# A change to a kernel

A Trainium2 kernel in raw Bass. Each change is traced through the code before it is run; then its result is given, and at the end why.

## The inputs

From the reference program:

~~~python
D_MODEL = 1024
BATCH = 1
SEQ = 256
DEPTH = 2
DEC_BATCH = 8
DEC_SEQ = 16
PAST_LEN = 128
CHUNK = 64
Q_BLOCK = 128
EPS = 1e-6
N_MOD = 6
POOL_GROUPS = 4
POOL_GDIM = 64
POOL_WIDTH = POOL_GROUPS * POOL_GDIM
POOL_WINDOWS = (2, 4, 8, 16)
POOL_HIST = max(POOL_WINDOWS) - 1
GMLP_GROUPS = 4
GMLP_GDIM = 64
GMLP_WIDTH = GMLP_GROUPS * GMLP_GDIM
GMLP_CHUNK = 128
ATT_HEADS = 4
ATT_QK_DIM = 64
ATT_V_DIM = 128
ATT_QK_WIDTH = ATT_HEADS * 2 * ATT_QK_DIM
ATT_WIDTH = ATT_HEADS * ATT_V_DIM
MIX_WIDTH = POOL_WIDTH + GMLP_WIDTH + ATT_WIDTH
IN_WIDTH = POOL_WIDTH + 2 * GMLP_WIDTH + 2 * ATT_QK_WIDTH + ATT_WIDTH
SPLIT_POINTS = (POOL_WIDTH, POOL_WIDTH + GMLP_WIDTH, POOL_WIDTH + 2 * GMLP_WIDTH,
                POOL_WIDTH + 2 * GMLP_WIDTH + ATT_QK_WIDTH,
                POOL_WIDTH + 2 * GMLP_WIDTH + 2 * ATT_QK_WIDTH)
REL_BUCKETS = 32
REL_MAX_DIST = 128
PEER_HEADS = 8
PEER_NKEYS = 128
PEER_EXPERTS = PEER_NKEYS * PEER_NKEYS
PEER_HALF = 128
PEER_TOPK = 16
def setup_inputs(seed: int = 0) -> dict:
    key = jax.random.key(seed)
    ks = jax.random.split(key, 32)
    f32 = jnp.float32
    D = D_MODEL
    def nrm(k, shape, s):
        return jax.random.normal(k, shape, f32) * s
    return {
        'x_prompt': nrm(ks[0], (BATCH, SEQ, D), 1.0),
        'x_sample': nrm(ks[1], (DEC_BATCH, DEC_SEQ, D), 1.0),
        'c_prompt': nrm(ks[2], (BATCH, D), 1.0),
        'c_sample': nrm(ks[3], (DEC_BATCH, D), 1.0),
        'cache_k': nrm(ks[4], (DEPTH, DEC_BATCH, PAST_LEN, ATT_HEADS, 2 * ATT_QK_DIM), 1.0),
        'cache_v': nrm(ks[5], (DEPTH, DEC_BATCH, PAST_LEN, ATT_HEADS, ATT_V_DIM), 1.0),
        'state_pool': nrm(ks[6], (DEPTH, DEC_BATCH, POOL_HIST, POOL_WIDTH), 1.0),
        'rel_bias': nrm(ks[7], (REL_BUCKETS, ATT_HEADS), 0.2),
        'w_ada': nrm(ks[8], (DEPTH, D, N_MOD * D), 0.5 * D ** -0.5),
        'b_ada': nrm(ks[9], (DEPTH, N_MOD * D), 0.02),
        'g_norm': 1.0 + nrm(ks[10], (DEPTH, 2, D), 0.05),
        'w_in': nrm(ks[11], (DEPTH, D, IN_WIDTH), D ** -0.5),
        'w_out': nrm(ks[12], (DEPTH, MIX_WIDTH, D), MIX_WIDTH ** -0.5),
        'w_pool': nrm(ks[13], (DEPTH, POOL_GROUPS, POOL_GDIM, POOL_GDIM), POOL_GDIM ** -0.5),
        's_pool': 1.0 + nrm(ks[14], (DEPTH, POOL_WIDTH), 0.1),
        'g_gv': 1.0 + nrm(ks[15], (DEPTH, GMLP_WIDTH), 0.05),
        'w_s': nrm(ks[16], (DEPTH, GMLP_GROUPS, GMLP_CHUNK, GMLP_CHUNK), GMLP_CHUNK ** -0.5),
        'b_s': 1.0 + nrm(ks[17], (DEPTH, GMLP_GROUPS, GMLP_CHUNK), 0.1),
        'g_qk': 1.0 + nrm(ks[18], (DEPTH, 2, ATT_QK_DIM), 0.05),
        'lam_vecs': nrm(ks[19], (DEPTH, 4, ATT_QK_DIM), 0.1),
        'g_sub': 1.0 + nrm(ks[20], (DEPTH, ATT_WIDTH), 0.05),
        'w_pq': nrm(ks[21], (DEPTH, D, PEER_HEADS * PEER_QDIM), D ** -0.5),
        'sub_keys': nrm(ks[22], (DEPTH, PEER_HEADS, 2, PEER_NKEYS, PEER_HALF), PEER_HALF ** -0.5),
        'u_tab': nrm(ks[23], (DEPTH, PEER_EXPERTS, D), D ** -0.5),
        'v_tab': nrm(ks[24], (DEPTH, PEER_EXPERTS, D), PEER_HEADS ** -0.5),
    }
def setup_inputs(seed=0):
    import zlib
    import numpy as np
    out = dict(_drawn_inputs(seed))
    spreads = {}
    factors = {'s_pool': 2.756, 'lam_vecs': 5.106, 'g_sub': 4.292, 'b_s': 3.014}
    for name, (base, spread) in spreads.items():
        noise = np.random.default_rng([zlib.crc32(name.encode()), seed]).standard_normal(out[name].shape)
        drawn = base * np.exp(spread * noise) if base else spread * noise
        out[name] = __import__('jax').numpy.asarray(drawn.astype(out[name].dtype))
    for name, factor in factors.items():
        out[name] = (out[name] * factor).astype(out[name].dtype)
    return out
~~~

## The kernel

This version passes the check below. Parts that the changes do not touch are left out, as marked.

~~~python
import math
from contextlib import ExitStack
import numpy as np
import concourse.bass as bass
from concourse import mybir
F32 = mybir.dt.float32
BF16 = mybir.dt.bfloat16
U32 = mybir.dt.uint32
ALU = mybir.AluOpType
ACT = mybir.ActivationFunctionType
AX = mybir.AxisListType
DEPTH, D, P = 2, 1024, 128
SEQ, NB, NS, PAST = 256, 8, 16, 128
# ... lines 14 to 17 left out
SEG = HIST + NS
NMOD = 6
C9 = 1 + NB
H = 4
CHUNK = 64
PH, TOPK, NKEY = 8, 16, 128
NEG = -1e30
BUCKETS = 32
DIST = 512
UNITS = 2 * DEPTH
WIDE = (P, SEQ)
NT = tuple(WIDE[n % 2] // P for n in range(UNITS))
T0 = tuple(sum(NT[:n]) for n in range(UNITS + 1))
TILES = T0[UNITS]
PARTS_OF = (2,) + (1,) * (TILES - 1)
EP0 = tuple(sum(PARTS_OF[:t]) for t in range(TILES + 1))
LINE = (NB * SEG, HIST + SEQ)
C_ID, C_ONE, C_BLK, C_MP, C_MS, C_IOTA, C_SEL, C_CNT = 0, 128, 256, 384, 512, 640, 768, 804
C_EPS = C_CNT + 2 * SEQ + 2
C_N = C_EPS + 1
# ... lines 38 to 49 left out
WSLOT = KD * P + NKEY
NWR = 4
MAPS = H * P + 2 * 64
ROUNDS = (((0, 4, 3, 5), (4, 8, 7, 9)), ((0, 2, 1, 3), (2, 4, 3, 5), (4, 6, 5, 7), (6, 8, 7, 9)))
R0 = tuple(sum(len(ROUNDS[m % 2]) for m in range(n)) for n in range(UNITS + 1))
TURNS = (2, 1, 2)
TR0 = tuple(sum(TURNS[m % 3] for m in range(t)) for t in range(TILES + 1))
LBANK = (5, 6, 4)
TBANK = ((4, 6), (4,), (6, 4))
PVBANK = (5, 5, 6)
OUTS = tuple(4 * n for n in range(UNITS + 1))
NR = 18
QUAD = 32
NFULL = 4 * 16
NCAND = NFULL + 12 * 4
NBATCH = P // 4
LAG = 16
HEAD = 104
def rows(kind, t, a, b):
# ... lines 69 to 105 stand in the diff
ADA_N = ADA_G * KD
ADA_W = 4 * 512
ADA_SP = 6
ADA_BUF = 7
ADA_LATE = (38, 39)
# ... lines 111 to 118 left out
ADA_TURN = [sum(ADA_SLOT[y] == ADA_SLOT[x] for y in range(ADA_SP, x + 1)) for x in range(ADA_N)]
FLIP_AT = {11 + f: (f,) for f in range(6)}
def build(nc, a, o):
    ctx = ExitStack()
    with ctx:
        here = [(nc.sbuf_base + 63) // 64 * 64]
        def at(name, shape, off, dt=F32):
            return nc.alloc_sbuf_tensor_at(name, [P] + shape, dt, offset=off)
# ... lines 127 to 129 left out
        def own(name, shape, dt=F32):
            return at(name, shape, room(int(np.prod(shape)) * (2 if dt == BF16 else 4)), dt)
        cst = own("cst", [C_N])
        par = [own(f"par{l}", [Q_N]) for l in range(DEPTH)]
        xg = [own(f"x{g}", [KD, WIDE[g]]) for g in range(2)]
        hg = [own(f"h{g}", [KD, WIDE[g]]) for g in range(2)]
        mods = [own(f"mods{l}", [NMOD * KD, C9]) for l in range(DEPTH)]
        keys = (2 * P, P, 2 * P)
        bias = [own(f"bias{k}", [H, keys[k]]) for k in range(3)]
        zaE = [own(f"zaE{g}", [2, LINE[g]]) for g in range(2)]
        lam = own("lam", [4 + 128])
        st = own("st", [160])
        resid = own("resid", [P])
        iob = own("iob", [TOPK], BF16)
        eU = [own(f"eU{s}", [P], U32) for s in range(3)]
        eV = [own(f"eV{s}", [P], U32) for s in range(3)]
        adot = [own(f"adot{s}", [P]) for s in range(3)]
        gate = [own(f"gate{s}", [P]) for s in range(3)]
        eF = own("eF", [P])
        cT = own("cT", [KD, 32])
# ... lines 150 to 155 stand in the diff
        X1, X2 = W + 16384, W + 24576
        qkT = [at(f"qkT{g}", [2 * H, WIDE[g]], W) for g in range(2)]
        vtok = [at(f"vtok{g}", [g + 1, 512], W + 8192) for g in range(2)]
        zv = [at(f"zv{g}", [g + 1, 256], W + (10240, 12288)[g]) for g in range(2)]
        zuT = [at(f"zuT{g}", [2, WIDE[g]], W + (11264, 14336)[g]) for g in range(2)]
# ... lines 161 to 193 left out
        half = [PH // 2, TOPK]
# ... lines 195 to 209 left out
        ysb = [hg[g][:].rearrange("p k n -> p (k n)")[:, 0:D] for g in range(2)]
        assert here[0] <= nc.sbuf_usable_end, (here[0], nc.sbuf_usable_end)
        ps = ctx.enter_context(nc.psum_tensor("ps", [P, 8, 512], F32))
        line_d = nc.dram_tensor("bias_line", (H, DIST), F32, kind="Internal").ap()
        def sem(name):
            return ctx.enter_context(nc.semaphore(name))
        def sems(name, n):
            return [sem(f"{name}{s}") for s in range(n)]
        ld_first, ld_const, ld_x, ld_hist, ld_bias, st_line, st_out = (sem(n) for n in ("ld_first", "ld_const", "ld_x", "ld_hist", "ld_bias", "st_line", "st_out"))
        ld_ada, ld_adp, ld_w, ld_r = sems("ld_ada", ADA_SP), sems("ld_adp", ADA_BUF), sems("ld_w", NWR), sems("ld_r", NR)
        silu_done, adm_pe, adm_ev, ada_tr, mods_done = (sem(n) for n in ("silu_done", "adm_pe", "adm_ev", "ada_tr", "mods_done"))
        flip_pe, flip_ev, line_pe, line_ev, bias_init, bias_done = (
            sem(n) for n in ("flip_pe", "flip_ev", "line_pe", "line_ev", "bias_init", "bias_done"))
        dve_chain = sem("dve_chain")
        sq_done, ss_pe, ms_done, rt_done, h_done, x_done = (
            sem(n) for n in ("sq_done", "ss_pe", "ms_done", "rt_done", "h_done", "x_done"))
        z_pe, z_ev = sem("z_pe"), sem("z_ev")
        qksq, qkss, qkms, qkrt, qk_done = (sem(n) for n in ("qksq", "qkss", "qkms", "qkrt", "qk_done"))
        pool_d, pool_pe, pool_ev = sem("pool_d"), sem("pool_pe"), sem("pool_ev")
        ws_done, vms_done, vrt_done, vn_done, gm_pe, gm_done = (
            sem(n) for n in ("ws_done", "vms_done", "vrt_done", "vn_done", "gm_pe", "gm_done"))
        lamdot, lamexp, qpad_done, apad_zero = sem("lamdot"), sem("lamexp"), sem("qpad_done"), sem("apad_zero")
        hist_zero, hist_in, hist_out, xn_done = (sem(n) for n in ("hist_zero", "hist_in", "hist_out", "xn_done"))
        lg_pe, mk_done, mx_done, exp_done, a_done, tr_pe, tr_ev, pv_pe = (
            sem(n) for n in ("lg_pe", "mk_done", "mx_done", "exp_done", "a_done", "tr_pe", "tr_ev", "pv_pe"))
        past_pe, past_ev, vln_done = sem("past_pe"), sem("past_ev"), sem("vln_done")
        osq, oss, oms, ort, o_done, wo_pe = (sem(n) for n in ("osq", "oss", "oms", "ort", "o_done", "wo_pe"))
        q2_pe, q2_ev, sc_pe, sc_ev = sem("q2_pe"), sem("q2_ev"), sem("sc_pe"), sem("sc_ev")
        tvs_done, texp_done, eu_done, ef_pe, ev_done, sel_done = (
# ... lines 239 to 245 stand in the diff
            def step(ins, s):
                ins.then_inc(s, 1)
                count[s.name] = count.get(s.name, 0) + 1
                eng.wait_ge(s, count[s.name])
            return step
        hist_s = [zaE[0][:, c, :].rearrange("p (b s) -> p b s", b=NB) for c in range(2)]
        def streams(x):
            return x.rearrange("p (b s) -> p b s", b=NB)
        def chunk(n, kind, i):
            return wring[W_AT[n, kind, i] % NWR]
# ... lines 256 to 261 stand in the diff
            elif kind == "maps":
                eng.wait_ge(gm_pe, n + 1)
            elif kind == "ck":
                eng.wait_ge(lg_pe, 4 * T0[n + 1])
            elif kind == "cv":
                eng.wait_ge(past_pe, n // 2 + 1)
            elif kind == "out":
                eng.wait_ge(wo_pe, KD * n + i + 1)
            else:
                eng.wait_ge(sc_pe, 2 * PH * n + i + 1)
        @block.sync
        def _(sp):
            sp.dma_start(cT[:], a["cT"]).then_inc(ld_first, 16)
            sp.dma_start(cst[:], a["cst"]).then_inc(ld_first, 16)
# ... lines 276 to 289 left out
            def load_w(n, kind, i):
# ... lines 291 to 294 left out
                src = {"z": "win", "maps": "maps", "ck": "ckT", "cv": "cv", "out": "wout", "pq": "wpq"}[kind]
                src = a[src][n // 2, n % 2] if kind == "maps" else a[src][n // 2, i]
                sp.dma_start(dst[:, 0:src.shape[-1]], src).then_inc(ld_w[w % NWR], 16)
# ... lines 298 to 311 left out
            for n in range(UNITS):
# ... lines 313 to 318 left out
                if n == 1:
                    sp.wait_ge(o_done, T0[2])
                    sp.dma_start(hin[:], a["spT"][1]).then_inc(ld_hist, 16)
            for g in range(2):
                sp.wait_ge(y_add, T0[UNITS - 1 + g])
# ... lines 324 to 326 left out
        def _(g):
            g.memset(brev[0][:, :, P:2 * P], NEG).then_inc(bias_init, 1)
            def toeplitz(k, q0, nq, k0, nk, first):
                src = bass.AP(line_d.tensor, DIST // 2 + first - (nq - 1), [[1, nq], [DIST, H], [1, nk]])
                g.dma_start(brev[k][q0:q0 + nq, :, k0:k0 + nk], src).then_inc(ld_bias, 16)
# ... lines 332 to 343 left out
                    g.wait_ge(adm_pe, ADA_PREV[x] + 1)
                g.dma_start(wada[ADA_SLOT[x]][:], a["wada"][x // KD, x % KD]).then_inc(ld_adp[ADA_SLOT[x]], 16)
            g.wait_ge(flip_pe, 6)
            g.wait_ge(adm_pe, ADA_N)
            for p, (kind, n) in enumerate(ORDER):
# ... lines 349 to 369 stand in the diff
            def copy(dst, src, **k):
                return act.activation(dst, src, ACT.Copy, **k)
            def rsqrt(dst, src, size, taken):
                step(act.activation(dst, src, ACT.Ln, bias=cst[:, C_EPS:C_EPS + 1], scale=1.0 / size), taken)
                return act.activation(dst, dst, ACT.Exp, scale=-0.5)
# ... lines 375 to 378 left out
            step(copy(line[0:H, :], ps[0:H, 7, :]), line_ev)
            act.dma_start(line_d, line[0:H, :]).then_inc(st_line, 16)
            def ada_copy(x):
# ... lines 382 to 384 left out
                act.wait_ge(adm_pe, x + 1)
                if m >= 2:
                    act.wait_ge(ada_tr, m - 1)
                copy(mpart[m % 2][:], ps[:, 2 + m % 2, :]).then_inc(adm_ev, 1)
            ada_copy(KD - 1)
# ... lines 390 to 395 stand in the diff
                        gelu(GELU_AT[p])
                    if p in WT_AT:
                        diagonals(WT_AT[p])
                at_[0] = max(at_[0], to)
            def tick(n, k):
                gathers(tick_at(n, k))
                if n == 0:
                    for x in ADA_AT.get(k, ()):
# ... lines 404 to 407 left out
            def clear():
                act.wait_ge(hist_zero, 1)
                act.wait_ge(sel_done, 1)
                copy(Wd[:].rearrange("p q m -> p (q m)"), zaE[1][:, 0, 0:1].broadcast_to([P, P * QUAD])).then_inc(wd_zero, 1)
            def gelu(t):
                act.wait_ge(u_dot, (t + 1) * P)
# ... lines 414 to 433 stand in the diff
                if n and w == 0:
                    act.wait_ge(h_done, 4 * n)
                rsqrt(rs[:, 0:WIDE[g]], ps[:, 6, 0:WIDE[g]], D, ms_done).then_inc(rt_done, 1)
                if g:
                    m = mods[l]
                    for k in range(KD):
                        act.wait_ge(xn_done, 4 * l + 2 * w + k // 4 + 1)
                        ins = act.activation(hg[1][:, k, :], hg[1][:, k, :], ACT.Identity, bias=m[:, 3 * w * KD + k, 0:1], scale=m[:, (3 * w + 1) * KD + k, 0:1])
                        if k % 4 == 3:
                            ins.then_inc(h_done, 1)
            def front(n):
                g, l = n % 2, n // 2
                N, x, h = WIDE[g], xg[g], hg[g]
                tiles = range(T0[n], T0[n + 1])
                if n != 1:
                    tick(n, T_NORM)
                if n > 1:
                    act.wait_ge(sel_done, T0[n])
                if l:
                    act.wait_ge(y_add, T0[n - 1])
# ... lines 454 to 509 left out
                for c in range(2):
                    scale = par[l][:, Q_SP + c:Q_SP + c + 1]
                    src = ps[:, 6, c * SEQ:c * SEQ + SEQ]
                    if g == 0:
                        src = ps[:, 6, c * SEQ:c * SEQ + NB * SEG].rearrange("p (b s) -> p b s", b=NB)[:, :, 0:NS]
# ... lines 515 to 528 left out
                for i, t in enumerate(tiles):
                    tick(n, T_TURN + i)
                    k = t % 3
                    if k == 0:
                        act.wait_ge(apad_zero, l + 1)
                        for b in range(2):
                            act.wait_ge(tr_pe, TR0[t] + b + 1)
                            hs = slice(2 * b, 2 * b + 2)
                            src = ps[:, TBANK[0][b], :].rearrange("p (h k q) -> p h k q", h=2, k=2)
# ... lines 538 to 540 left out
                            copy(aT[:, hs, 1, :], src[:, :, 1, :]).then_inc(tr_ev, 1)
                        act.wait_ge(past_pe, l + 1)
                        copy(o_past[:], ps[:, 4, :]).then_inc(past_ev, 1)
                    elif k == 1:
                        act.wait_ge(tr_pe, TR0[t] + 1)
                        copy(aT[:, :, 0, :], ps[:, 4, :].rearrange("p (h q) -> p h q", h=H)).then_inc(tr_ev, 1)
                    else:
                        for b in range(2):
# ... lines 549 to 551 left out
                            copy(aT[:, 2 * b:2 * b + 2].rearrange("p h k q -> p (h k q)"), ps[:, TBANK[2][b], :]).then_inc(tr_ev, 1)
# ... lines 553 to 569 left out
                def scores_out(u):
                    act.wait_ge(sc_pe, 2 * PH * n + u + 1)
                    for i in range(NT[n]):
                        ins = copy(picking(n)[0][i][:, u, :], ps[:, 6, i * P:(i + 1) * P])
                    ins.then_inc(sc_ev, 1)
                for u in range(2 * PH):
# ... lines 576 to 579 left out
                    copy(q2[u % 2][n == 0][:, 0:N], ps[:, 4 + u % 2, 0:N]).then_inc(q2_ev, 1)
# ... lines 581 to 586 left out
                    if n == 0 and u in ADA_PQ:
                        ada_copy(ADA_PQ[u])
                scores_out(2 * PH - 1)
                if n:
                    for i, t in enumerate(tiles):
# ... lines 592 to 605 stand in the diff
            front(2)
            gathers(RES_OF[2] + 1)
            front(3)
            gathers(END + 1)
        @block.vector
        def _(dve):
            step = counted(dve)
            chain = dve_chain
            tt, ts, stt, red = nc.vector.tensor_tensor, nc.vector.tensor_scalar, nc.vector.scalar_tensor_tensor, nc.vector.tensor_reduce
            recip = nc.vector.reciprocal
            dve.wait_ge(ld_first, 16 * 4)
            step(nc.vector.tensor_copy(iob[:], cst[:, C_IOTA:C_IOTA + TOPK]), chain)
            step(nc.vector.memset(zaE[1][:, :, 0:HIST], 0.0), hist_zero)
            def modulation(m):
# ... lines 620 to 622 left out
                src = ps[:, 7, 0:4 * 4 * C9].rearrange("p (c q e) -> p q c e", c=4, q=4)
                for i in range(2):
# ... lines 625 to 628 left out
                    ins = tt(dst, src[:, 2 * i:2 * i + 2], bada, ALU.add)
                    if j % 3 == 1:
                        step(ins, chain)
                        gn = par[l][:, Q_GN + j // 3 * KD:Q_GN + (j // 3 + 1) * KD].unsqueeze(2).broadcast_to([P, KD, C9])
                        ins = stt(mods[l][:, rows_, :], mods[l][:, rows_, :], 1.0, gn, ALU.add, ALU.mult)
                    step(ins, mods_done)
            modulation(0)
            def bias_part(f):
                k, half = f // 2, f % 2
                dve.wait_ge(flip_pe, f + 1)
                step(nc.vector.tensor_copy(bias[k][:, 2 * half:2 * half + 2, :].rearrange("p h k -> p (h k)"), ps[:, 7, 0:2 * keys[k]]), flip_ev)
                if f == 5:
                    nc.vector.memset(bias[1][0:CHUNK, :, CHUNK:P], NEG)
                    step(nc.vector.memset(bias[2][0:CHUNK, :, P + CHUNK:2 * P], NEG), bias_done)
            at_ = [0]
            def gathers(to):
# ... lines 645 to 654 stand in the diff
                if n == 0:
                    if k in SPREAD_AT:
                        modulation(SPREAD_AT[k])
                    for f in FLIP_AT.get(k, ()):
                        bias_part(f)
            def dot(p):
                n = ORDER[p][1]
# ... lines 662 to 672 stand in the diff
                m = mods[t // 3]
                row = 5 * KD
                x = xg[int(t % 3 > 0)]
# ... lines 676 to 682 stand in the diff
                y = ysb[0].rearrange("p (k b s) -> p k b s", k=KD, b=NB)
                src = ps[:, 2:4, :].rearrange("p v (k b s) -> p (v k) b s", k=4, b=NB)
                step(tt(y, src, m[:, row:row + KD, 1:C9].unsqueeze(3).broadcast_to([P, KD, NB, NS]), ALU.mult), chain)
                step(tt(x[:].rearrange("p k n -> p (k n)"), x[:].rearrange("p k n -> p (k n)"), ysb[0], ALU.add), y_add)
            def spread(m, g, row, k0, k1):
                if g:
                    return m[:, row + k0:row + k1, 0:1].broadcast_to([P, k1 - k0, SEQ])
                return m[:, row + k0:row + k1, 1:C9].unsqueeze(3).broadcast_to([P, k1 - k0, NB, NS])
            def prompt_norm(n, w):
# ... lines 692 to 695 left out
                for k in (0, 4):
                    tt(hg[1][:, k:k + 4, :], xg[1][:, k:k + 4, :], r.unsqueeze(1).broadcast_to([P, 4, SEQ]), ALU.mult).then_inc(xn_done, 1)
            def front(n):
                g, l = n % 2, n // 2
                N, x, h = WIDE[g], xg[g], hg[g]
                tiles = range(T0[n], T0[n + 1])
# ... lines 702 to 793 left out
                def gmlp():
                    dve.wait_ge(gm_pe, n + 1)
                    reps, wide = ((NB, NS), (2, P))[g]
                    for c in range(2):
                        bs = pl[:, Q_BS + c * P:Q_BS + c * P + wide].unsqueeze(1).broadcast_to([P, reps, wide])
                        src = ps[:, 4, c * N:(c + 1) * N].rearrange("p (n i) -> p n i", n=reps)
# ... lines 800 to 802 left out
                for i, t in enumerate(tiles):
# ... lines 804 to 810 left out
                    for e in range(4):
                        dve.wait_ge(lg_pe, 4 * t + e + 1)
                        src = ps[:, LBANK[(4 * i + e) % 3], 0:2 * keys[k]].rearrange("p (h k) -> p h k", h=2)
# ... lines 814 to 833 left out
                row = 2 * KD
                for c in range(KD):
                    tick(n, T_OUT + c)
                    dve.wait_ge(wo_pe, KD * n + c + 1)
                    src = ps[:, 4 + c % 2, 0:N]
# ... lines 839 to 888 left out
            def experts(n, i, t, part):
                l = n // 2
                size = PH // PARTS_OF[t]
                hs = slice(part * size, (part + 1) * size)
                js = slice(part * 2 * size, (part + 1) * 2 * size)
                ks = slice(part * size * TOPK, (part + 1) * size * TOPK)
# ... lines 895 to 928 left out
                step(tt(tv[:, hs], tv[:, hs], top.unsqueeze(2).broadcast_to([P, size, TOPK]), ALU.subtract), tvs_done)
                lo = slice(0, size)
                ts(ta[:, lo], ti[:, hs], 4, None, ALU.logical_shift_right)
                ts(tb[:, lo], ti[:, hs], 2, None, ALU.logical_shift_right)
                step(nc.vector.tensor_copy(tif[:, lo], ti[:, hs]), chain)
                ts(taf[:, lo], ta[:, lo], 1.0, None, ALU.mult)
                step(ts(tbf[:, lo], tb[:, lo], 1.0, -12.0, ALU.mult, ALU.add), chain)
                ts(below[:, lo], tif[:, lo], float(NFULL), None, ALU.is_ge)
                step(tt(taf[:, lo], taf[:, lo], tbf[:, lo], ALU.max), chain)
                step(stt(tif[:, lo], taf[:, lo], -16.0, tif[:, lo], ALU.mult, ALU.add), chain)
                step(ts(tbf[:, lo], taf[:, lo], 12.0, -48.0, ALU.mult, ALU.add), chain)
                step(tt(tbf[:, lo], tbf[:, lo], below[:, lo], ALU.mult), chain)
                step(tt(tbf[:, lo], tbf[:, lo], tif[:, lo], ALU.add), chain)
                sh = sif[:, js].rearrange("p (h j) k -> p h j k", j=2)
                io = iob[:].unsqueeze(1).broadcast_to([P, wide, TOPK])
                e4 = eq[:, 0:size]
                e3 = e4.rearrange("p h a b -> p (h a) b")
                for j, pos in enumerate((taf, tbf)):
                    if j:
                        between(7)
# ... lines 949 to 958 stand in the diff
                step(red(top, tv[:, hs], AX.X, ALU.add), chain)
                step(recip(top, top), chain)
                ins = tt(gate[t % 3][:, ks].rearrange("p (h k) -> p h k", h=size), tv[:, hs], top.unsqueeze(2).broadcast_to([P, size, TOPK]), ALU.mult)
                step(ins, sel_done if part + 1 == PARTS_OF[t] else chain)
            front(0)
            front(1)
            gathers(RES_OF[0] + 1)
            front(2)
            gathers(RES_OF[2] + 1)
            front(3)
            gathers(END + 1)
        @block.tensor
        def _(pe):
            mm = nc.tensor.matmul
            idn = cst[:, C_ID:C_ID + P]
            ones = cst[:, C_ONE:C_ONE + P]
            blk = cst[:, C_BLK:C_BLK + P]
            sel = cst[:, C_SEL:C_SEL + 4 * C9]
            pe.wait_ge(ld_first, 16 * 4)
            mm(ps[0:H, 7, :], relb[0:BUCKETS, :], oneh[0:BUCKETS, :], start=True, stop=True).then_inc(line_pe, 1)
# ... lines 979 to 991 left out
            def spread(m):
# ... lines 993 to 998 left out
                for c in range(4):
                    ins = mm(ps[:, 7, c * 4 * C9:(c + 1) * 4 * C9], mpart[m % 2][:, c * P:(c + 1) * P], sel, start=True, stop=True)
# ... lines 1001 to 1004 left out
            def turn_bias(f):
                k, half = f // 2, f % 2
# ... lines 1007 to 1009 left out
                if f:
                    pe.wait_ge(flip_ev, f)
                src = brev[k][:, 2 * half:2 * half + 2, :].rearrange("p h k -> p (h k)")
                mm(ps[:, 7, 0:2 * keys[k]], flip[:, int(k == 0), :], src, start=True, stop=True).then_inc(flip_pe, 1)
            at_ = [0]
# ... lines 1015 to 1025 stand in the diff
                at_[0] = max(at_[0], to)
            def tick(n, k):
                gathers(tick_at(n, k))
                if n == 0:
                    if k in SPREAD_AT:
                        spread(SPREAD_AT[k])
                    for x in ADA_AT.get(k, ()):
                        product(x)
                    for f in FLIP_AT.get(k, ()):
                        turn_bias(f)
            def tokens(t):
                if t:
                    pe.wait_ge(u_dot, t * P)
                g = int(t % 3 > 0)
                cols = slice((t % 3 - 1) * P * g, (t % 3 - 1) * P * g + P)
                for k in range(KD):
                    ins = nc.tensor.transpose(ps[:, k // 4, k % 4 * P:(k % 4 + 1) * P], hg[g][:, k, cols], idn)
                ins.then_inc(htok_pe, 1)
            def turn_indices(t):
                pe.wait_ge(eu_done, EP0[t + 1])
                if t == 0:
                    pe.wait_ge(mods_done, DEPTH * NMOD)
                if turned[0]:
                    pe.wait_ge(ev_done, turned[0])
                if turned[1]:
                    pe.wait_ge(wd_done, turned[1])
# ... lines 1052 to 1081 stand in the diff
                N, h = WIDE[g], hg[g]
                tiles = range(T0[n], T0[n + 1])
                def square_sum(k):
                    ins = mm(ps[:, 6, 0:N], ones, sq[g][:, k, :], start=(k == 0), stop=(k == KD - 1))
                    if k == KD - 1:
                        ins.then_inc(ss_pe, 1)
                def weight(kind, i, k):
                    return chunk(n, kind, i)[:, k * P:(k + 1) * P]
# ... lines 1090 to 1096 left out
                for u in range(ZN):
                    tick(n, T_Z + u)
                    if n == 1 and u == 5:
                        turn_indices(0)
# ... lines 1101 to 1143 left out
                def logits(i, t):
                    k = t % 3
                    for e in range(4):
# ... lines 1147 to 1154 left out
                        else:
                            pe.wait_ge(mk_done, 4 * T0[n] + f - 2)
                        j, pair = e // 2, e % 2
# ... lines 1158 to 1180 left out
                def turn(i, t):
                    k = t % 3
                    pe.wait_ge(a_done, t + 1)
                    pe.wait_ge(mk_done, 4 * T0[n + 1])
# ... lines 1185 to 1220 left out
                for i, t in enumerate(tiles):
# ... lines 1222 to 1225 left out
                    mm(ps[:, 4, :], ones, o_sq[t % 3][:], start=True, stop=True).then_inc(oss, 1)
                for c in range(KD):
                    tick(n, T_OUT + c)
                    if c == 0:
                        pe.wait_ge(oms, T0[n + 1])
# ... lines 1231 to 1233 left out
                    for k in range(KD):
                        if c == 0 and k == 4:
                            pe.wait_ge(o_done, T0[n + 1])
# ... lines 1237 to 1253 left out
                for u in range(2 * PH):
# ... lines 1255 to 1258 left out
                    for k in range(KD):
                        if u == 0:
                            pe.wait_ge(h_done, 4 * n + 2 + k // 4 + 1)
                        ins = mm(ps[:, 4 + u % 2, 0:N], weight("pq", u, k), h[:, k, :], start=(k == 0), stop=(k == KD - 1))
# ... lines 1263 to 1267 left out
                    if n == 0 and u == 3:
                        tokens(0)
                scores(2 * PH - 1)
                if n == 0:
                    spread(ADA_G - 1)
                if n:
# ... lines 1274 to 1280 stand in the diff
            front(2)
            gathers(RES_OF[2] + 1)
            front(3)
            gathers(END + 1)
def buckets():
    r = np.arange(-DIST // 2, DIST // 2)
    n = np.abs(r)
    large = np.minimum(15, 8 + np.floor(2 * np.log2(np.maximum(n, 8) / 8) + 1e-9).astype(int))
    bucket = np.where(r > 0, 16, 0) + np.where(n < 8, n, large)
    return (bucket[None, :] == np.arange(BUCKETS)[:, None]).astype(np.float32)
def constants():
    c = np.zeros((P, C_N), np.float32)
    i = np.arange(P)
    c[:, C_ID:C_ID + P] = np.eye(P)
# ... lines 1295 to 1299 left out
    q = np.arange(4 * C9)
# ... lines 1301 to 1311 left out
    return np.stack([f128, f16], axis=1).astype(np.float32)
def kernel(x_prompt, x_sample, c_prompt, c_sample, cache_k, cache_v, state_pool, rel_bias, w_ada, b_ada,
# ... lines 1314 to 1317 left out
    A = np.asarray
    con = np.ascontiguousarray
# ... lines 1320 to 1323 left out
    small = [
# ... lines 1325 to 1327 left out
        np.tile(A(g_qk).transpose(0, 2, 1), (1, 2, 1)),
        A(g_sub).reshape(DEPTH, H, P).transpose(0, 2, 1),
        np.repeat(A(b_s).reshape(DEPTH, 2, 2, P), 64, axis=2).transpose(0, 2, 1, 3).reshape(DEPTH, P, 2 * P),
# ... lines 1331 to 1333 left out
    ws = A(w_s).transpose(0, 3, 1, 2)
    wss = np.tile(A(w_s)[:, :, :NS, :NS].transpose(0, 3, 1, 2), (1, NB, 1, NB))
    wpool = A(w_pool).reshape(DEPTH, 2, P, 64).transpose(0, 2, 1, 3).reshape(DEPTH, P, 128)
    maps = np.stack([np.concatenate([v.reshape(DEPTH, P, H * P), wpool], axis=2) for v in (wss, ws)], axis=1)
    sk = A(sub_keys).reshape(DEPTH, 2 * PH, NKEY, P).transpose(0, 1, 3, 2)
    given = {
        "x0": con(A(x_sample).reshape(NB * NS, KD, P).transpose(2, 1, 0)),
        "x1": con(A(x_prompt).reshape(SEQ, KD, P).transpose(2, 1, 0)),
        "cT": con(np.pad(c, ((0, 32 - C9), (0, 0))).reshape(32, KD, P).transpose(2, 1, 0)),
        "cst": constants(),
        "flip": flips(),
        "oneh": buckets(),
        "rel_bias": A(rel_bias),
        "par": con(np.concatenate(small, axis=2)),
        "wada": con(A(w_ada).reshape(DEPTH, KD, P, ADA_G // DEPTH, ADA_W).transpose(0, 3, 1, 2, 4).reshape(ADA_G, KD, P, ADA_W)),
        "win": con(columns(w_in, ZG)),
        "maps": con(maps),
        "wout": con(columns(w_out, [P * n for n in range(KD)])),
        "wpq": con(np.concatenate([columns(w_pq, [P * n for n in range(2 * PH)]), sk], axis=3)),
# ... lines 1353 to 1360 stand in the diff
        wanted |= {f"y{g}": (P, KD, WIDE[g]), f"v{g}": (DEPTH, P, g + 1, H * P), f"k{g}": (DEPTH, P, H, WIDE[g])}
    nc = bacc.Bacc("TRN2", target_bir_lowering=False, num_devices=1)
    ins = {n: nc.dram_tensor(f"in_{n}", v.shape, F32, kind="ExternalInput").ap() for n, v in given.items()}
    outs = {n: nc.dram_tensor(f"out_{n}", s, F32, kind="ExternalOutput").ap() for n, s in wanted.items()}
    build(nc, ins, outs)
    got = run_bass_kernel_spmd(nc, [{f"in_{n}": v for n, v in given.items()}], core_ids=[0]).results[0]
    r = {n: np.asarray(got[f"out_{n}"]) for n in wanted}
    y = [r[f"y{g}"].transpose(2, 1, 0).reshape(WIDE[g], D) for g in range(2)]
    v = [r[f"v{g}"].transpose(0, 2, 1, 3).reshape(DEPTH, WIDE[g], H, P) for g in range(2)]
    k = [r[f"k{g}"].transpose(0, 3, 2, 1) for g in range(2)]
    ps_ = r["pool0"].reshape(DEPTH, P, 2, NB, HIST).transpose(0, 3, 4, 2, 1).reshape(DEPTH, NB, HIST, 256)
    pp = r["pool1"].transpose(0, 3, 1, 2).reshape(DEPTH, 1, HIST, 256)
    return (con(y[1].reshape(1, SEQ, D)), con(y[0].reshape(NB, NS, D)),
            con(k[1].reshape(DEPTH, 1, SEQ, H, P)), con(v[1].reshape(DEPTH, 1, SEQ, H, P)),
            con(pp), con(k[0].reshape(DEPTH, NB, NS, H, P)),
            con(v[0].reshape(DEPTH, NB, NS, H, P)), con(ps_),
            con(r["gv"].reshape(DEPTH, NB, NS, 256)))
~~~

## The check

Each version is built for the chip and then run in the instruction-level simulator with its race detector on. The run must end, and the outputs must be finite and agree with the reference within bounds. A version can fail by a data race, a semaphore race, a deadlock, NaN or inf, wrong values, a read of memory that it has not written, or a refusal by the build. The simulator fills memory that was never written with NaN and refuses most reads of bytes that still belong to an earlier tile.

## Change 1, to the kernel above

~~~diff
--- before.py
+++ after.py
@@ -69,37 +69,53 @@
     return [(kind, t * P + i) for i in range(a, b)]
 def mixed(x, y):
     return [e for pair in zip(x, y) for e in pair]
+FUSED = (4, 5)
+TURNED = tuple(t for t in range(TILES) if t not in FUSED)
+TI = {t: i for i, t in enumerate(TURNED)}
+FI = {t: i for i, t in enumerate(FUSED)}
+NDG = 3
 ORDER = []
 for _l in range(DEPTH):
     _t = 3 * _l
-    _h = (HEAD, P)[_l]
-    ORDER += rows("u", _t, (P - HEAD) * _l, P) + rows("v", _t, 0, _h) + mixed(rows("v", _t, _h, P), rows("u", _t + 1, 0, P - _h))
-    ORDER += rows("u", _t + 1, P - _h, P) + rows("u", _t + 2, 0, LAG) + mixed(rows("u", _t + 2, LAG, P), rows("v", _t + 1, 0, P - LAG))
+    if _l:
+        ORDER += rows("u", _t, P - HEAD, P) + rows("v", _t, 0, P) + rows("f", _t + 1, 0, P) + rows("f", _t + 2, 0, P)
+        continue
+    ORDER += rows("u", _t, 0, P) + rows("v", _t, 0, HEAD) + mixed(rows("v", _t, HEAD, P), rows("u", _t + 1, 0, P - HEAD))
+    ORDER += rows("u", _t + 1, P - HEAD, P) + rows("u", _t + 2, 0, LAG) + mixed(rows("u", _t + 2, LAG, P), rows("v", _t + 1, 0, P - LAG))
     ORDER += rows("v", _t + 1, P - LAG, P)
-    if _l + 1 < DEPTH:
-        ORDER += rows("v", _t + 2, 0, HEAD) + mixed(rows("v", _t + 2, HEAD, P), rows("u", _t + 3, 0, P - HEAD))
-    else:
-        ORDER += rows("v", _t + 2, 0, P)
+    ORDER += rows("v", _t + 2, 0, HEAD) + mixed(rows("v", _t + 2, HEAD, P), rows("u", _t + 3, 0, P - HEAD))
 END = len(ORDER)
 AT = {e: p for p, e in enumerate(ORDER)}
-TOK_AT = {AT["u", t * P]: t for t in range(TILES)}
-GELU_AT = {AT["u", t * P + P - 1] + 1: t for t in range(TILES)}
-WT_AT = {AT["v", t * P]: t for t in range(TILES)}
-OUT_AT = {AT["v", t * P + P - 1] + 1: t for t in range(TILES)}
+FIRST_OF = {t: AT["f" if t in FUSED else "u", t * P] for t in range(TILES)}
+TOK_AT = {p: t for t, p in FIRST_OF.items()}
+GELU_AT = {AT["u", t * P + P - 1] + 1: t for t in TURNED}
+WT_AT = {AT["v", t * P]: t for t in TURNED}
+OUT_AT = {AT["f" if t in FUSED else "v", t * P + P - 1] + 1: t for t in range(TILES)}
 RES_AT = {p + (3 if t < TILES - 1 else 0): t for p, t in OUT_AT.items()}
 RES_OF = {t: p for p, t in RES_AT.items()}
+Y_BANK = (2, 2, 2, 2, 4, 2)
+YT_BANK = (2, 2, 2, 2, 6, 6)
+Y_FREE = (None, None, None, None, None, 3)
+SIZE = [2 if kind == "f" else 1 for kind, n in ORDER]
+BASE = [sum(SIZE[:p]) for p in range(END)]
+SLOT = [b % NR for b in BASE]
+assert all(size == 1 or b % 2 == 0 for size, b in zip(SIZE, BASE))
+LOADS = [sum(SLOT[q] == SLOT[p] for q in range(p + 1)) for p in range(END)]
+def holders(p):
+    held = [next((q for q in range(p - 1, -1, -1) if (slot - SLOT[q]) % NR < SIZE[q]), None) for slot in range(SLOT[p], SLOT[p] + SIZE[p])]
+    return sorted({q for q in held if q is not None})
 LOG_EXP = "natural_log_exp_and_others"
 T_NORM, T_Z, T_MAPS, T_LG, T_TURN, T_ONORM, T_OUT, T_NORM2, T_PQ, T_EXP = 0, 1, 19, 20, 22, 24, 26, 34, 35, 51
 COST = [8] + [4] * ZN + [5] + [8, 8, 10, 10, 20, 6] + [4] * KD + [8] + [5] * (2 * PH) + [6] * 16
 FIRST = [0] + [7] * ZN + [6] + [9, 9, 12, 12, 24, 8] + [8] * KD + [20] + [11] * (2 * PH) + [6] * 8
 LEAD = 24
-SPAN = ((0, 0), (0, AT["u", T0[1] * P] - LEAD), (AT["u", 2 * P] + 1, AT["v", 2 * P] + HEAD - 16), (RES_OF[2] + 1, AT["u", T0[3] * P] - LEAD))
+SPAN = ((0, 0), (0, FIRST_OF[T0[1]] - LEAD), (AT["u", 2 * P] + 1, AT["v", 2 * P] + HEAD - 16), (RES_OF[2] + 1, FIRST_OF[T0[3]] - LEAD))
 def tick_at(n, k):
     a, b = SPAN[n]
     last = T_EXP + 8
     if k >= last:
         t = T0[n] + 1
-        return b + LEAD + (AT["u", t * P] - LEAD - b - LEAD) * (k + 1 - last) // 8
+        return b + LEAD + (FIRST_OF[t] - LEAD - b - LEAD) * (k + 1 - last) // 8
     cost = FIRST if n == 1 else COST[:last]
     return a + (b - a) * sum(cost[:k + 1]) // sum(cost)
 ADA_G = DEPTH * NMOD // 2
@@ -150,6 +166,8 @@
         wring = [own(f"wring{s}", [WSLOT]) for s in range(NWR)]
         G0 = room(NR * D * 4)
         ring = [at(f"ring{s}", [D], G0 + s * D * 4) for s in range(NR)]
+        pair = [at(f"pair{s}", [2 * D], G0 + s * 2 * D * 4) for s in range(NR // 2)]
+        dg = [own(f"dg{s}", [P]) for s in range(NDG)]
         WD = room(P * QUAD * 4)
         Wd = at("Wd", [P, QUAD], WD)
         W = room(38912)
@@ -239,7 +257,9 @@
             sem(n) for n in ("tvs_done", "texp_done", "eu_done", "ef_pe", "ev_done", "sel_done"))
         htok_pe, u_dot, gelu_done, w_done, w_pe, wd_zero, wd_done = (
             sem(n) for n in ("htok_pe", "u_dot", "gelu_done", "w_done", "w_pe", "wd_zero", "wd_done"))
+        f_gelu, f_diag, f_pe = sem("f_gelu"), sem("f_diag"), sem("f_pe")
         v_pe, y_ev, y_pe, y_add = sem("v_pe"), sem("y_ev"), sem("y_pe"), sem("y_add")
+        one_row = a["uv"].rearrange("e (j d) -> (e j) d", j=2)
         block = ctx.enter_context(nc.Block())
         def counted(eng):
             count = {}
@@ -256,6 +276,12 @@
         def loaded(eng, n, kind, i):
             w = W_AT[n, kind, i]
             eng.wait_ge(ld_w[w % NWR], 16 * (w // NWR + 1))
+        def row_loaded(eng, p):
+            eng.wait_ge(ld_r[SLOT[p]], 16 * LOADS[p])
+        def weighed(eng, t, c):
+            eng.wait_ge(v_pe, TI[t] * NBATCH + c + 1)
+        def summed(eng, m):
+            eng.wait_ge(f_pe, FI[m // P] * P + m % P + 1)
         def used(eng, n, kind, i):
             if kind == "z":
                 eng.wait_ge(z_pe, ZN * n + i + 1)
@@ -349,21 +375,27 @@
                 t, i = n // P, n % P
                 if p == 15:
                     g.wait_ge(mods_done, DEPTH * NMOD)
-                if p >= NR:
-                    before, m = ORDER[p - NR]
+                for q in holders(p):
+                    before, m = ORDER[q]
                     if before == "u":
                         g.wait_ge(u_dot, m + 1)
+                    elif before == "v":
+                        weighed(g, m // P, m % P // 4)
                     else:
-                        g.wait_ge(v_pe, m // 4 + 1)
-                if kind == "u":
+                        summed(g, m)
+                if kind == "f":
+                    if i == 0:
+                        g.wait_ge(eu_done, EP0[t] + 1)
+                    g.indirect_dma_start(pair[SLOT[p] // 2][:], None, a["uv"], bass.IndirectOffsetOnAxis(ap=eU[t % 3][:, i:i + 1], axis=0)).then_inc(ld_r[SLOT[p]], 16)
+                elif kind == "u":
                     if i * PARTS_OF[t] % P == 0:
                         g.wait_ge(eu_done, EP0[t] + i * PARTS_OF[t] // P + 1)
-                    g.indirect_dma_start(ring[p % NR][:], None, a["u"], bass.IndirectOffsetOnAxis(ap=eU[t % 3][:, i:i + 1], axis=0)).then_inc(ld_r[p % NR], 16)
+                    g.indirect_dma_start(ring[SLOT[p]][:], None, one_row, bass.IndirectOffsetOnAxis(ap=eU[t % 3][:, i:i + 1], axis=0)).then_inc(ld_r[SLOT[p]], 16)
                 else:
                     if i == 0:
-                        g.wait_ge(ev_done, t + 1)
+                        g.wait_ge(ev_done, TI[t] + 1)
                     tok = QUAD * (i % 4) + i // 4
-                    g.indirect_dma_start(ring[p % NR][:], None, a["v"], bass.IndirectOffsetOnAxis(ap=eV[t % 3][:, tok:tok + 1], axis=0)).then_inc(ld_r[p % NR], 16)
+                    g.indirect_dma_start(ring[SLOT[p]][:], None, one_row, bass.IndirectOffsetOnAxis(ap=eV[t % 3][:, tok:tok + 1], axis=0)).then_inc(ld_r[SLOT[p]], 16)
         @block.scalar
         def _(act):
             step = counted(act)
@@ -390,6 +422,8 @@
             at_ = [0]
             def gathers(to):
                 for p in range(at_[0], to):
+                    if p < END and ORDER[p][0] == "f":
+                        gelu_one(ORDER[p][1])
                     if p in OUT_AT:
                         outputs(OUT_AT[p])
                     if p in GELU_AT:
@@ -414,20 +448,27 @@
                 act.activation(adot[t % 3][:], adot[t % 3][:], ACT.Gelu).then_inc(gelu_done, 1)
                 if t < T0[UNITS - 1]:
                     act.preload_act_table_set(LOG_EXP)
+            def gelu_one(m):
+                act.wait_ge(u_dot, m + 1)
+                one = adot[m // P % 3][:, m % P:m % P + 1]
+                act.activation(one, one, ACT.Gelu).then_inc(f_gelu, 1)
             def diagonals(t):
-                act.wait_ge(w_pe, t + 1)
+                act.wait_ge(w_pe, TI[t] + 1)
                 act.wait_ge(wd_zero, 1)
-                if t:
-                    act.wait_ge(v_pe, NBATCH * t)
+                if TI[t]:
+                    act.wait_ge(v_pe, NBATCH * TI[t])
                 dst = Wd[:].rearrange("p (q c) m -> p q (c m)", q=4)[:, :, 0:QUAD * QUAD:QUAD + 1]
                 copy(dst, ps[:, 7, 0:P].rearrange("p (q c) -> p q c", q=4)).then_inc(wd_done, 1)
             def outputs(t):
-                act.wait_ge(v_pe, NBATCH * (t + 1))
+                if t in FUSED:
+                    summed(act, t * P + P - 1)
+                else:
+                    weighed(act, t, NBATCH - 1)
                 if t:
                     act.wait_ge(y_add, t)
                 if t % 3 == 1:
                     act.wait_ge(htok_pe, t + 2)
-                copy(ysb[int(t % 3 > 0)], ps[:, 2:4, :].rearrange("p b d -> p (b d)")).then_inc(y_ev, 1)
+                copy(ysb[int(t % 3 > 0)], ps[:, Y_BANK[t]:Y_BANK[t] + 2, :].rearrange("p b d -> p (b d)")).then_inc(y_ev, 1)
             def root(n, w):
                 act.wait_ge(ss_pe, 2 * n + w + 1)
                 g, l = n % 2, n // 2
@@ -592,14 +633,15 @@
                         for k in range(8):
                             tick(n, T_EXP + 8 * i + k)
                         softmax(n, t, 0)
-                        indices(t)
+                        if t in TI:
+                            indices(t)
             def softmax(n, t, part):
                 act.wait_ge(tvs_done, EP0[t] + part + 1)
                 v = tvs[n == 0][:, part * PH // PARTS_OF[t]:(part + 1) * PH // PARTS_OF[t], :]
                 act.activation(v, v, ACT.Exp).then_inc(texp_done, 1)
             def indices(t):
-                act.wait_ge(ef_pe, t + 1)
-                copy(eV[t % 3][:], ps[:, 7, 0:P]).then_inc(ev_done, 1)
+                act.wait_ge(ef_pe, TI[t] + 1)
+                copy(eV[t % 3][:], ps[:, 7, 0:P], bias=1.0).then_inc(ev_done, 1)
             front(0)
             front(1)
             gathers(RES_OF[0] + 1)
@@ -645,10 +687,12 @@
                 for p in range(at_[0], to):
                     if p in WT_AT:
                         weights(WT_AT[p])
+                    if p < END and ORDER[p][0] in "uf":
+                        dot(p)
+                    if p and ORDER[p - 1][0] == "f":
+                        diagonal(ORDER[p - 1][1])
                     if p in RES_AT:
                         y_residual(RES_AT[p])
-                    if p < END and ORDER[p][0] == "u":
-                        dot(p)
                 at_[0] = max(at_[0], to)
             def tick(n, k):
                 gathers(tick_at(n, k))
@@ -662,11 +706,19 @@
                 t, k = n // P, n % P
                 if k == 0:
                     dve.wait_ge(htok_pe, t + 1)
-                dve.wait_ge(ld_r[p % NR], 16 * (p // NR + 1))
-                nc.vector.tensor_tensor_reduce(ring[p % NR][:], ring[p % NR][:], ps[:, 0:2, :].rearrange("p b d -> p (b d)"), 1.0, 0.0,
+                row_loaded(dve, p)
+                row = pair[SLOT[p] // 2][:, 0:D] if ORDER[p][0] == "f" else ring[SLOT[p]][:]
+                nc.vector.tensor_tensor_reduce(row, row, ps[:, 0:2, :].rearrange("p b d -> p (b d)"), 1.0, 0.0,
                                                ALU.mult, ALU.add, adot[t % 3][:, k:k + 1]).then_inc(u_dot, 1)
+            def diagonal(m):
+                t, i = m // P, m % P
+                f = FI[t] * P + i
+                dve.wait_ge(f_gelu, f + 1)
+                if f >= NDG:
+                    dve.wait_ge(f_pe, f - NDG + 1)
+                ts(dg[f % NDG][:], cst[:, C_ID:C_ID + P], adot[t % 3][:, i:i + 1], gate[t % 3][:, i:i + 1], ALU.mult, ALU.mult).then_inc(f_diag, 1)
             def weights(t):
-                dve.wait_ge(gelu_done, t + 1)
+                dve.wait_ge(gelu_done, TI[t] + 1)
                 tt(adot[t % 3][:], adot[t % 3][:], gate[t % 3][:], ALU.mult).then_inc(w_done, 1)
             def y_residual(t):
                 dve.wait_ge(y_pe, t + 1)
@@ -676,7 +728,7 @@
                 if t % 3:
                     cols = slice((t % 3 - 1) * P, (t % 3) * P)
                     for k in range(KD):
-                        src = ps[:, 2 + k // 4, k % 4 * P:(k % 4 + 1) * P]
+                        src = ps[:, YT_BANK[t] + k // 4, k % 4 * P:(k % 4 + 1) * P]
                         ins = stt(x[:, k, cols], src, m[:, row + k, 0:1], x[:, k, cols], ALU.mult, ALU.add)
                     step(ins, y_add)
                     return
@@ -949,10 +1001,13 @@
                     step(tt(e3, pos[:, lo].rearrange("p h k -> p (h k)").unsqueeze(2).broadcast_to([P, wide, TOPK]), io, ALU.is_equal), chain)
                     step(tt(e4, e4, sh[:, :, j, :].unsqueeze(2).broadcast_to([P, size, TOPK, TOPK]), ALU.mult), chain)
                     step(red(pick[j][:, 0:wide], e3, AX.X, ALU.add), chain)
-                if t:
-                    dve.wait_ge(ef_pe, t)
+                before = sum(s < t for s in TURNED)
+                if before:
+                    dve.wait_ge(ef_pe, before)
                 step(stt(eF[:, ks], pick[0][:, 0:wide], float(NKEY), pick[1][:, 0:wide], ALU.mult, ALU.add), chain)
-                if l:
+                if t in TI:
+                    step(ts(eF[:, ks], eF[:, ks], 2.0, float(2 * l * NKEY * NKEY), ALU.mult, ALU.add), chain)
+                elif l:
                     step(ts(eF[:, ks], eF[:, ks], float(l * NKEY * NKEY), None, ALU.add), chain)
                 step(nc.vector.tensor_copy(eU[t % 3][:, ks], eF[:, ks]), eu_done)
                 dve.wait_ge(texp_done, EP0[t] + part + 1)
@@ -1015,11 +1070,15 @@
             turned = [0, 0]
             def gathers(to):
                 for p in range(at_[0], to):
+                    if TOK_AT.get(p, 0) in FUSED:
+                        tokens(TOK_AT[p])
+                    if p and ORDER[p - 1][0] == "f":
+                        weigh_one(p - 1)
                     if p in OUT_AT:
                         turn_outputs(OUT_AT[p])
                     if p in WT_AT:
                         turn_weights(WT_AT[p])
-                    if TOK_AT.get(p, 0):
+                    if TOK_AT.get(p, 0) and TOK_AT[p] not in FUSED:
                         tokens(TOK_AT[p])
                     if p < END and ORDER[p][0] == "v" and ORDER[p][1] % 4 == 3:
                         batch(ORDER[p][1] // 4)
@@ -1052,30 +1111,41 @@
                 nc.tensor.transpose(ps[:, 7, 0:P], eF[:], idn).then_inc(ef_pe, 1)
                 turned[0] += 1
             def turn_weights(t):
-                pe.wait_ge(w_done, t + 1)
+                pe.wait_ge(w_done, TI[t] + 1)
                 pe.wait_ge(ev_done, turned[0])
                 if turned[1]:
                     pe.wait_ge(wd_done, turned[1])
                 nc.tensor.transpose(ps[:, 7, 0:P], adot[t % 3][:], idn).then_inc(w_pe, 1)
                 turned[1] += 1
+            def weigh_one(p):
+                m = ORDER[p][1]
+                t, i = m // P, m % P
+                f = FI[t] * P + i
+                if i == 0 and Y_FREE[t] is not None:
+                    pe.wait_ge(y_add, Y_FREE[t] + 1)
+                row_loaded(pe, p)
+                pe.wait_ge(f_diag, f + 1)
+                for half in range(2):
+                    ins = mm(ps[:, Y_BANK[t] + half, :], dg[f % NDG][:], pair[SLOT[p] // 2][:, D + half * 512:D + (half + 1) * 512], start=(i == 0), stop=(i == P - 1))
+                ins.then_inc(f_pe, 1)
             def batch(b):
                 t, c = b // NBATCH, b % NBATCH
                 if c == 0:
-                    pe.wait_ge(wd_done, t + 1)
+                    pe.wait_ge(wd_done, TI[t] + 1)
                     if t:
                         pe.wait_ge(y_add, t)
                 at4 = [AT["v", 4 * b + q] for q in range(4)]
                 for p in at4:
-                    pe.wait_ge(ld_r[p % NR], 16 * (p // NR + 1))
+                    row_loaded(pe, p)
                 for half in range(2):
                     for q in range(4):
-                        ins = mm(ps[QUAD * q:QUAD * q + QUAD, 2 + half, :], Wd[:, QUAD * q + c, :], ring[at4[q] % NR][:, half * 512:(half + 1) * 512],
+                        ins = mm(ps[QUAD * q:QUAD * q + QUAD, 2 + half, :], Wd[:, QUAD * q + c, :], ring[SLOT[at4[q]]][:, half * 512:(half + 1) * 512],
                                  start=(c == 0), stop=(c == NBATCH - 1), tile_position=(0, QUAD * q))
                 ins.then_inc(v_pe, 1)
             def turn_outputs(t):
                 pe.wait_ge(y_ev, t + 1)
                 for k in range(KD):
-                    ins = nc.tensor.transpose(ps[:, 2 + k // 4, k % 4 * P:(k % 4 + 1) * P], ysb[int(t % 3 > 0)][:, k * P:(k + 1) * P], idn)
+                    ins = nc.tensor.transpose(ps[:, YT_BANK[t] + k // 4, k % 4 * P:(k % 4 + 1) * P], ysb[int(t % 3 > 0)][:, k * P:(k + 1) * P], idn)
                 ins.then_inc(y_pe, 1)
             def front(n):
                 g, l = n % 2, n // 2
@@ -1274,7 +1344,8 @@
                     for i, t in enumerate(tiles):
                         for k in range(8):
                             tick(n, T_EXP + 8 * i + k)
-                        turn_indices(t)
+                        if t in TI:
+                            turn_indices(t)
             front(0)
             front(1)
             gathers(RES_OF[0] + 1)
@@ -1353,8 +1424,7 @@
         "spT": con(A(state_pool).reshape(DEPTH, NB, HIST, 2, P).transpose(0, 4, 3, 1, 2).reshape(DEPTH, P, 2 * NB * HIST)),
         "ckT": con(A(cache_k).transpose(0, 3, 4, 1, 2).reshape(DEPTH, H, P, NB * PAST)),
         "cv": con(A(cache_v).transpose(0, 3, 2, 1, 4).reshape(DEPTH, H, PAST, NB * P)),
-        "u": con(A(u_tab).reshape(DEPTH * NKEY * NKEY, D)),
-        "v": con(A(v_tab).reshape(DEPTH * NKEY * NKEY, D)),
+        "uv": np.concatenate([A(u_tab).reshape(DEPTH * NKEY * NKEY, D), A(v_tab).reshape(DEPTH * NKEY * NKEY, D)], axis=1),
     }
     wanted = {"gv": (DEPTH, NB * NS, 256), "pool0": (DEPTH, P, 2 * NB * HIST), "pool1": (DEPTH, 2, P, HIST)}
     for g in range(2):
~~~

### Trace

1. Hunks in order.
- Host tables: `FUSED = (4, 5)`, `TURNED`, `TI`, `FI`, a new `ORDER` with kind "f", plus `SIZE`, `BASE`, `SLOT`, `LOADS`, `holders`, `Y_BANK`, `YT_BANK`, `Y_FREE` and `SPAN` through `FIRST_OF`.
- SBUF: `pair` aliases `ring`; `dg` is three [P] fp32 tiles, 1536 bytes.
- Semaphores `f_gelu`, `f_diag`, `f_pe`; view `one_row` of `uv`; helpers `row_loaded`, `weighed`, `summed`.
- Pool: waits by `holders`, gathers of 2D or D elements.
- Scalar: `gelu_one`, `TI` counts, `outputs` from `Y_BANK`, `bias=1.0` on `eV`.
- Vector: `dot` now precedes `y_residual`; `diagonal` is new; doubled indices for `TURNED` tiles.
- Tensor: `tokens` early for fused tiles, `weigh_one`, `YT_BANK`, `turn_indices` only for `TI`.
- Host: `u` and `v` joined along axis 1.

2. Does `ORDER` still hold every row once? Layer 0 gives u0 whole, v0, u1, u2, v1, v2 and u3 rows 0..23 (`P - HEAD` = 24). Layer 1 gives u3 from 24, v3 0..127, then f4 and f5. Single rows: 4 tiles x 2 x 128 = 1024, so f4 starts at p = 1024 (F4), f5 at 1152 (F5), and `END` = 1280. Complete.

3. Slots. `BASE[1024]` = 1024, slot 1024 % 18 = 16, pair 8, covering slots 16 and 17. The next f has base 1026, slot 0. Bases stay even and 18 is even, so no pair straddles the ring's end. Last f: base 1534, slot 4. Pair s sits at `G0 + s * 2 * D * 4`, exactly ring slots 2s and 2s+1.

4. Are reused slots free? For p = 1024 the holders are 1006 and 1007, which are v3 rows 110 and 111 (v3 starts at 896). `weighed(g, 3, 27)` waits `v_pe` >= 3*32+28 = 124, and batch 27 reads rows 108..111. For p = 1033 (slot 16 again) the holder is p = 1024 and `summed` waits `f_pe` >= 1. That increment follows `f_diag`, which follows `f_gelu`, which follows `u_dot`, so the in-place dot on the low half is finished too.

5. Can another load meet a wait on `ld_r`? A pair load increments only its even slot, and `LOADS` counts equal `SLOT` values, so it matches. Both readers of an f row wait before `f_pe`, and the next load of that slot is issued only after `f_pe`. One load per semaphore is in flight.

6. Indices. `one_row` has 65536 rows of 1024; row 2e is u, 2e+1 is v. For tile 3, `ts(..., 2.0, 2*NKEY*NKEY)` gives 2e+32768, at most 65534. `eV` gets the transposed value plus 1.0, at most 65535, exact in fp32. A Copy activation with immediate bias fits ScalarE's `func(scale*in+bias)`. Tiles 4 and 5 take `elif l`, adding 16384, and address 2048-wide rows of `uv`. Tile 0 runs two parts, each doubling only its own `ks`. The right tables are read.

7. `eF` reuse: `before` is 0,1,2,3,4,4 for t = 0..5. PE transposes `eF` four times, so `ef_pe` reaches 4. Tile 5 overwrites what only VectorE copied into `eU`, and `step` waits there.

8. `diagonal`: `ts` has an fp32 SBUF input and two [P,1] fp32 scalars, legal together. The adot column comes through `f_gelu`; the gate was written under `step`. For f = 3, slot 0, the wait is `f_pe` >= 1, the release of f = 0; for f = 255 it is 253. `dg[t,t]` = gelu * gate; dg.T @ v-half gives token-major weighted rows, summed from `start=(i == 0)` to i = 127 in two separate banks. The algebra is right.

9. Does f4 in banks 4 and 5 meet front(3)? Its `q2` products used banks 4 and 5, read by ScalarE under `q2_ev`. `scores(15)` on PE consumes the last q2 copy; its wait is among omitted lines, but PE can hardly use the copy without it. By `SPAN[3]`, tile 4's experts end near F4-24; the remaining ticks of front(3) reach F4+104 (13 positions each) and PE issues nothing else in them, since `if t in TI` skips `turn_indices`. VectorE's last reads there (the out projection) precede norm2, whose `h_done` PE waits for.

10. Banks 6 and 7 for `turn_outputs(4)`: PE waits `y_ev` >= 5, from ScalarE's `outputs(4)`, later in its FIFO than `scores_out(15)`, `indices(3)` and `diagonals(3)`. For tile 5, `outputs(5)` waits `y_add` >= 5, which is `y_residual(4)` finished with banks 6 and 7 and `turn_outputs(4)` finished with `ysb[1]`. Banks 2 and 3 for f5: `Y_FREE[5]` = 3 gives `y_add` >= 4, after `y_residual(3)`. No overlap remains.

11. `ysb[1]` lies over the first half of `hg[1]`. `outputs(4)` waits `htok_pe` >= 6, the end of `tokens(5)`.

12. Deadlock at F4? PE: `tokens(4)` needs `u_dot` 512, met before v3. VectorE: `dot(F4)`. ScalarE: `gelu_one`, then `outputs(3)` with `v_pe` 128. PE: `turn_outputs(3)`. VectorE reaches `y_residual(3)` at F4+3 after `diagonal` f = 2, which has no `f_pe` wait. It proceeds.

13. At F5: VectorE runs `dot(F5)` before the last tile-4 diagonal. PE issues `tokens(5)` first (`u_dot` 640, already met), then `weigh_one`, then `turn_outputs(4)`. Diagonal f = 127 needs `f_pe` 125, given at PE's p = F5-3. ScalarE: `gelu_one(F5)`, then `outputs(4)` with `f_pe` 128. The order of `tokens` before `weigh_one` is what avoids a cycle. At END, VectorE's `diagonal(END-1)` precedes the residual, PE's `weigh_one` precedes `turn_outputs(5)`, and `outputs(5)` waits 256.

14. Tile 5's experts inside f4: Pool waits `eu_done` >= 7 only at f5's first row, after all f4 gathers are issued. VectorE reaches `between(7)` before its `texp_done` wait, so ScalarE's `gelu_one` calls up to F4+103 find their dots and `softmax` follows. No cycle.

15. `RES_OF[0]` is 282, u1 row 26, whose slot holder is p = 264, a row of v0 or u1 that does not need `y_add` 1. At `RES_OF[1]` (v2 row 3) there is no dot. `RES_OF[2]` is u3 row 26, likewise behind tile-2 rows. All free.

16. Space. Visible buffers: x and h 24576, mods 3456, bias 10240, W 38912, Wd 16384, ring 73728, wring 18432, zaE 4152, small ones about 9400, cst 5276, in all about 204.5 thousand bytes. `par` is two of `Q_N`, not printed; even at 600 words each the total with `dg` is near 211 thousand, against about 212,800. That is close, and `Q_N` and `sbuf_base` are unseen, so the risk stays open but small.

17. Weighing: no fault was followed to a failure. The riskiest new access is `weigh_one` accumulating in banks 4 and 5 and then 2 and 3 while other engines still finish there; `pe.wait_ge(y_add, Y_FREE[t] + 1)` closes the second, and program order after the scores closes the first. The residual doubts are the space total and table loads around interleaved Gelu and Exp. The forecast is a pass.

Verdict before the run: it passes the check (chance of passing: 83 in 100).

### Result

The version passed the check. It also gave the right result on a Trainium2 chip.

## Why change 1 passed

A near version read memory that it had not written, or went out of bounds:

~~~text
RuntimeError: Attempt to read data for sbuf tensor ring16_101 (id: 58) accessed memory that's potentially conflicting with
  - pair8_111 (line 141, 
~~~

From that version to this one:

~~~diff
--- before.py
+++ after.py
@@ -96,4 +96,5 @@
 Y_BANK = (2, 2, 2, 2, 4, 2)
 YT_BANK = (2, 2, 2, 2, 6, 6)
+Y_FREE = (None, None, None, None, None, 3)
 SIZE = [2 if kind == "f" else 1 for kind, n in ORDER]
 BASE = [sum(SIZE[:p]) for p in range(END)]
@@ -707,5 +708,5 @@
                     dve.wait_ge(htok_pe, t + 1)
                 row_loaded(dve, p)
-                row = ring[SLOT[p]][:]
+                row = pair[SLOT[p] // 2][:, 0:D] if ORDER[p][0] == "f" else ring[SLOT[p]][:]
                 nc.vector.tensor_tensor_reduce(row, row, ps[:, 0:2, :].rearrange("p b d -> p (b d)"), 1.0, 0.0,
                                                ALU.mult, ALU.add, adot[t % 3][:, k:k + 1]).then_inc(u_dot, 1)
@@ -1121,7 +1122,6 @@
                 t, i = m // P, m % P
                 f = FI[t] * P + i
-                if i == 0:
-                    if Y_BANK[t] == 2:
-                        pe.wait_ge(y_add, t - FI[t])
+                if i == 0 and Y_FREE[t] is not None:
+                    pe.wait_ge(y_add, Y_FREE[t] + 1)
                 row_loaded(pe, p)
                 pe.wait_ge(f_diag, f + 1)
~~~

The easiest place to break was the alias: `pair8` covers the bytes of `ring16` and `ring17`. At p = 1024, `SLOT` is 16, so the pool queue loads both rows through `pair[SLOT[p] // 2]`. VectorE then takes the u half. `row = pair[SLOT[p] // 2][:, 0:D] if ORDER[p][0] == "f"` keeps that read, and the in-place write, on the tensor that was loaded; `weigh_one` reads the v half through `pair` too.

The near version had `row = ring[SLOT[p]][:]`. Its message names a read of `ring16_101` against `pair8_111`, which fits the first fused row; a second write under the ring name never came into play. The addresses were equal, so the deciding rule is the checker's ownership of bytes by tensor, and it comes from the message. No chip run of the near version is shown.

The other direction is safe: all "f" rows come last, so no ring tensor is read again after a pair takes its bytes, and `holders` waits for both earlier rows. The `Y_FREE` edit changes no value: for tile 5 the old wait was `t - FI[t]` = 4 and the new one is 3 + 1 = 4, and tile 4 has none in either version.

The trace in hindsight. The forecast was right, but the risk that the near version hit was not closed. Step 3 showed that a pair sits exactly on two ring slots and stopped at addresses; step 4 proved the order of reuse. Neither asked under which name `dot` reads, and the `row` line is never quoted. Recounted slots, `f_pe`, `y_add`, `eu_done` and the visible byte sum agree. Step 9 leaned on left-out waits in `scores`, step 14 on the left-out `between`, and step 16 on a guessed `Q_N`. The build settles the space doubt. The run with its race detector and the correct chip result go against a fault from steps 9 and 14 in what was run, though they print none of the missing lines.

To carry over. When a change lays a second tensor over the bytes of an old one, check for each read that it uses the name under which those bytes were last written, as well as the address and the semaphore.
